# A change to a kernel

A Trainium2 kernel in raw Bass. Each change is traced through the code before it is run; then its result is given, and at the end why.

## The inputs

From the reference program:

~~~python
D_MODEL = 1024
BATCH = 1
SEQ = 1024
DEPTH = 1
CHUNK = 64
EPS = 1e-6
SSD_HEADS = 16
SSD_HEAD_DIM = 64
SSD_INNER = SSD_HEADS * SSD_HEAD_DIM
SSD_GROUPS = 4
SSD_HPG = SSD_HEADS // SSD_GROUPS
SSD_STATE = 128
SSD_CONV = 4
SSD_CONV_CH = SSD_INNER + 2 * SSD_GROUPS * SSD_STATE
HG_HEADS = 8
HG_KDIM = 128
HG_VDIM = 128
HG_K = HG_HEADS * HG_KDIM
HG_V = HG_HEADS * HG_VDIM
MIX_WIDTH = SSD_INNER + HG_V
IN_SIZES = (SSD_INNER, SSD_CONV_CH, SSD_HEADS, HG_K, HG_K, HG_V, HG_V)
IN_COLS = SSD_INNER + SSD_CONV_CH + SSD_HEADS + 2 * HG_K + 2 * HG_V
PEER_HEADS = 8
PEER_KEYS = 128
PEER_EXPERTS = PEER_KEYS * PEER_KEYS
PEER_TOPK = 16
PEER_QDIM = 256
PEER_HALF = PEER_QDIM // 2
PEER_BLOCK = 128
kernel_name = "hymba_ssd_hgrn2_peer_block"
_drawn_inputs = setup_inputs
def setup_inputs(seed: int = 0) -> dict:
    key = jax.random.key(seed)
    ks = jax.random.split(key, 20)
    f32 = jnp.float32
    nrm = lambda k, shape, sc: jax.random.normal(k, shape, f32) * sc
    dt0 = jnp.exp(jax.random.uniform(ks[4], (DEPTH, SSD_HEADS), f32, np.log(1e-3), np.log(1e-1)))
    return {
        "x": nrm(ks[0], (BATCH, SEQ, D_MODEL), 1.0),
        "ln_mix_w": 1.0 + nrm(ks[1], (DEPTH, D_MODEL), 0.05),
        "w_in": nrm(ks[2], (DEPTH, D_MODEL, IN_COLS), D_MODEL ** -0.5),
        "conv_w": nrm(ks[3], (DEPTH, SSD_CONV, SSD_CONV_CH), SSD_CONV ** -0.5),
        "conv_b": nrm(ks[5], (DEPTH, SSD_CONV_CH), 0.02),
        "dt_bias": dt0 + jnp.log(-jnp.expm1(-dt0)),
        "a_log": jnp.log(jax.random.uniform(ks[6], (DEPTH, SSD_HEADS), f32, 1.0, 16.0)),
        "d_skip": 1.0 + nrm(ks[7], (DEPTH, SSD_HEADS), 0.1),
        "ssd_norm_w": 1.0 + nrm(ks[8], (DEPTH, SSD_INNER), 0.05),
        "lb_logits": 1.0 + nrm(ks[9], (DEPTH + 1, HG_K), 0.1),
        "hg_norm_w": 1.0 + nrm(ks[10], (DEPTH, HG_V), 0.05),
        "w_out": nrm(ks[11], (DEPTH, MIX_WIDTH, D_MODEL), MIX_WIDTH ** -0.5),
        "ln_ffn_w": 1.0 + nrm(ks[12], (DEPTH, D_MODEL), 0.05),
        "w_query": nrm(ks[13], (DEPTH, D_MODEL, PEER_HEADS * PEER_QDIM), D_MODEL ** -0.5),
        "sub_keys": nrm(ks[14], (DEPTH, PEER_HEADS, 2, PEER_KEYS, PEER_HALF), PEER_HALF ** -0.5),
        "u_table": nrm(ks[15], (DEPTH, PEER_EXPERTS, D_MODEL), D_MODEL ** -0.5),
        "v_table": nrm(ks[16], (DEPTH, PEER_EXPERTS, D_MODEL), 0.5),
        "ln_final_w": 1.0 + nrm(ks[17], (D_MODEL,), 0.05),
    }
def setup_inputs(seed=0):
    import zlib
    import numpy as np
    out = dict(_drawn_inputs(seed))
    spreads = {}
    factors = {'lb_logits': 4.035}
    for name, (base, spread) in spreads.items():
        noise = np.random.default_rng([zlib.crc32(name.encode()), seed]).standard_normal(out[name].shape)
        drawn = base * np.exp(spread * noise) if base else spread * noise
        out[name] = __import__('jax').numpy.asarray(drawn.astype(out[name].dtype))
    for name, factor in factors.items():
        out[name] = (out[name] * factor).astype(out[name].dtype)
    return out
~~~

## The kernel

This version passes the check below. Parts that the changes do not touch are left out, as marked.

~~~python
from contextlib import ExitStack
import concourse.bass as bass
from concourse import mybir
ALU = mybir.AluOpType
ACT = mybir.ActivationFunctionType
AX = mybir.AxisListType
F32 = mybir.dt.float32
U32 = mybir.dt.uint32
P = 128
SEQ, D = 1024, 1024
NB = SEQ // P
KT = D // P
EPS = 1e-6
HALF, HC = SEQ // 2, NB // 2
# ... lines 15 to 19 left out
SSD_PARTS = [slice(i * P, (i + 1) * P) for i in range(CT)] + [slice(CT * P, SSD_COLS)]
# ... lines 21 to 25 left out
HG_PARTS = [slice(0, P), slice(P, 2 * P), slice(2 * P, HG_COLS)]
# ... lines 27 to 31 left out
PH, TOPK, KEYS = 8, 16, 128
GRID = [(0, 1, 16), (1, 2, 8), (2, 4, 5), (4, 8, 3), (8, 16, 1)]
NCAND = sum((j - i) * m for i, j, m in GRID)
WQ, WKEYS = KT * 2 * P, 2 * KEYS
WK = WQ + WKEYS
DB = NB // 2
DU, GU = PH * DB, PH * (NB - DB)
# ... lines 39 to 41 left out
NG = KEYS // GE
SLOTS = 2 * GE
UT = 3
PAIRS = GU * TOPK // 2
ROWS = GU * TOPK
UNIT = TOPK // 2
# ... lines 48 to 54 stand in the diff
    return slice(c * P, (c + 1) * P)
class Own:
    def __init__(self, eng, sem, per=0):
        self.eng, self.sem, self.per, self.base, self.n = eng, sem, per, 0, 0
    def at(self, i):
        self.base, self.n = i * self.per, 0
# ... lines 61 to 69 left out
    def wait(self):
        self.eng.wait_ge(self.sem, past(self.base + self.n))
# ... lines 72 to 78 left out
def constants(nc, pool, C, filled, cut, ident_ready):
    nc.gpsimd.memset(C["ident"][:], 0.0).then_inc(filled, 1)
    pool.wait_ge(filled, 1)
    nc.gpsimd.affine_select(out=C["ident"][:], in_=C["ident"][:], compare_op=ALU.not_equal, fill=1.0,
                            base=0, pattern=[[-1, P]], channel_multiplier=1).then_inc(ident_ready, 1)
# ... lines 84 to 89 left out
    nc.gpsimd.affine_select(out=C["tri"][:], in_=C["tri"][:], compare_op=ALU.is_ge, fill=0.0,
                            base=0, pattern=[[1, P]], channel_multiplier=-1)
    nc.gpsimd.affine_select(out=C["below"][:], in_=C["below"][:], compare_op=ALU.is_ge, fill=1.0e30,
                            base=0, pattern=[[1, P]], channel_multiplier=-1)
    nc.gpsimd.affine_select(out=C["reset"][:].rearrange("p (c l) -> p c l", l=P),
                            in_=C["reset"][:].rearrange("p (c l) -> p c l", l=P),
                            compare_op=ALU.is_gt, fill=0.0,
                            base=0, pattern=[[0, NB], [1, P]], channel_multiplier=0)
    n = 0
    for j in range(LEVELS):
        h = P >> (j + 1)
        m = C["lmask"][:, j, :].rearrange("p (q two r) -> p q two r", two=2, r=h)
# ... lines 102 to 110 left out
    nc.gpsimd.affine_select(out=C["lmask"][:, LEVELS, :], in_=C["lmask"][:, LEVELS, :],
                            compare_op=ALU.is_equal, fill=0.0,
                            base=0, pattern=[[-1, P]], channel_multiplier=1).then_inc(cut, 1)
    pool.wait_ge(cut, n + 1)
def input_norm(nc, x, ln_w, w_ssd, C, hnT, w_group, group_in):
    with ExitStack() as ctx:
        def sb(name, shape, dt=F32):
            return ctx.enter_context(nc.sbuf_tensor("nrm_" + name, shape, dt))
# ... lines 119 to 122 left out
        def sem(name):
            primed.append(plain_sem(name))
            return primed[-1]
# ... lines 126 to 170 left out
        def _(dve):
            for half in range(2):
                hb = slice(HC * half, HC * (half + 1))
                dve.wait_ge(squared, past(HC * (half + 1)))
                nc.vector.tensor_scalar(ss[:, hb], ss[:, hb], 1.0 / D, EPS, ALU.mult, ALU.add).then_inc(meaned, 1)
# ... lines 176 to 202 left out
class Heads:
    def __init__(self, nc, ctx, first, hw):
        def sb(name, shape, dt=F32):
            return ctx.enter_context(nc.sbuf_tensor("head_" + name, shape, dt))
        self.primed = []
        def plain_sem(name):
            return ctx.enter_context(nc.semaphore("head_" + name))
        def sem(name):
            self.primed.append(plain_sem(name))
            return self.primed[-1]
# ... lines 213 to 230 left out
    def second(self, nc, ctx):
        def sb(name, shape):
            return ctx.enter_context(nc.sbuf_tensor("head_" + name, shape, F32))
# ... lines 234 to 258 left out
def heads_dve(nc, dve, prep, H, u, half, part, reset, raw_v):
# ... lines 260 to 263 left out
    def spans(js):
        for j in js:
            h = P >> (j + 1)
            gv, wv = halves(G, j), halves(W[:, j, :], j)
            at = gv[:, :, 0, h - 1:h].to_broadcast([P, HALF // (2 * h), h])
            nc.vector.tensor_tensor(wv[:, :, 0, :], at, gv[:, :, 0, :], ALU.subtract)
            nc.vector.tensor_tensor(wv[:, :, 1, :], gv[:, :, 1, :], at, ALU.subtract).then_inc(H.span, 1)
# ... lines 271 to 277 left out
    if part == 0:
# ... lines 279 to 281 left out
        nc.vector.tensor_scalar(k, G, -1.0, 1.0, ALU.mult, ALU.add).then_inc(H.gate_ready, 1)
        nc.vector.tensor_copy(H.v[half][:], raw_v).then_inc(H.v_ready, 1)
    elif part == 1:
        dve.wait_ge(H.gate_logged, past(n + 1))
        nc.vector.tensor_tensor_scan(G, reset, G, 0.0, ALU.mult, ALU.add).then_inc(H.summed, 1)
        dve.wait_ge(H.summed, past(n + 1))
        spans(range(EARLY_LEVELS))
    elif part == 2:
        spans(range(EARLY_LEVELS, LEVELS))
        gc = G.rearrange("p (c l) -> p c l", l=P)
        nc.vector.tensor_tensor(ke.rearrange("p (c l) -> p c l", l=P),
                                gc[:, :, P - 1:P].to_broadcast([P, HC, P]), gc, ALU.subtract).then_inc(H.span, 1)
# ... lines 294 to 301 left out
def ssd(nc, w, w_in, w_ssd, par, w_hg, lb_logits, C, hnT, Y, spent, hw, H):
    with ExitStack() as ctx:
        def sb(name, shape, dt=F32):
            return ctx.enter_context(nc.sbuf_tensor("ssd_" + name, shape, dt))
        primed = []
        def plain_sem(name):
            return ctx.enter_context(nc.semaphore("ssd_" + name))
        def sem(name):
            primed.append(plain_sem(name))
            return primed[-1]
        def psum(name, shape):
            return ctx.enter_context(nc.psum_tensor("ssd_" + name, shape, F32))
# ... lines 314 to 540 left out
        def _(dve):
# ... lines 542 to 545 left out
            def prepare(u, half, part):
# ... lines 547 to 563 left out
                if part == 0:
                    prep.at(n)
                    dve.wait_ge(piece_out, past((n + 1) * SSD_PIECES))
                    nc.vector.tensor_tensor(step5[:, 0], rawz[:, hb, XW:XW + HPG], per_head(pu[:, DTB:DTB + HPG]),
                                            ALU.add).then_inc(dt_raw, 1)
                    convolve(0)
                    dve.wait_ge(dt_exp, past(2 * n + 2))
                    nc.vector.tensor_scalar(step5[:, 2], step5[:, 1], 1.0, None, ALU.add).then_inc(dt_onep, 1)
# ... lines 572 to 600 left out
            def body(u, last):
                pu = pr[:, bass.ds(u, 1), :].rearrange("p o c -> p (o c)")
                for c in range(NB):
# ... lines 604 to 640 left out
                    ins = nc.vector.tensor_tensor(state[:], state[:],
                                                  ps_state[:, 0:XW].rearrange("p (r d) -> p r d", r=HPG), ALU.add)
# ... lines 643 to 646 left out
                    own.done(nc.vector.tensor_tensor(y[:], y[:], ps_y[:, 1], ALU.add))
                    own.done(nc.vector.tensor_tensor(y[:], y[:], skip[:], ALU.add))
                    own.done(nc.vector.tensor_tensor(
                        Y[:, c, bass.ds(u * XW, XW)], y[:].rearrange("p r d -> p (r d)"), zs[:, c, :], ALU.mult))
# ... lines 651 to 657 left out
def hgrn(nc, w_hg, C, hnT, Y, osq, ysq, sel, sel_zeroed, H):
    with ExitStack() as ctx:
        def sb(name, shape, dt=F32):
            return ctx.enter_context(nc.sbuf_tensor("hg_" + name, shape, dt))
        primed = []
        def plain_sem(name):
            return ctx.enter_context(nc.semaphore("hg_" + name))
        def sem(name):
            primed.append(plain_sem(name))
            return primed[-1]
        def psum(name, shape):
            return ctx.enter_context(nc.psum_tensor("hg_" + name, shape, F32))
# ... lines 670 to 675 left out
        ss = sb("ss", [P, NB])
        masked = sb("masked", [P, LEVELS + 1, P])
        att = sb("att", [P, P])
        att2 = sb("att2", [P, P])
# ... lines 680 to 686 stand in the diff
        ps_turn2 = psum("ps_turn2", [P, 512])
        ps_o = psum("ps_o", [P, 512])
        ps_state = psum("ps_state", [P, 512])
# ... lines 690 to 707 left out
        def _(sp):
            prime(sp, primed)
            with sp.Fori(2, HEADS) as u:
                for i, part in enumerate(HG_PARTS):
                    sp.wait_ge(piece_made, past(u * 2 * HG_PIECES - (HG_PIECES - i - 1 if i < 2 else 0)))
                    sp.dma_start(w[:, :, part], w_hg[bass.ds(u, 1), :, :, part].rearrange("o p k c -> p (o k) c")
                                 ).then_inc(H.w_in[i], 16)
        @block.gpsimd
        def _(pool):
            nc.gpsimd.memset(zero[:], 0.0).then_inc(zero_ready, 1)
            pool.wait_ge(sel_zeroed, 16 * (P // SELB))
# ... lines 719 to 776 left out
        def _(act):
# ... lines 778 to 791 left out
            def prepare(n, half, part):
# ... lines 793 to 796 left out
                hb, ht = slice(half * HC, (half + 1) * HC), slice(half * HALF, (half + 1) * HALF)
# ... lines 798 to 825 left out
                            act.wait_ge(y_squared, past(b))
                            nc.scalar.activation(raw_f[:], Y[:, b, 0:D], ACT.Square,
                                                 accum_out=ysq[:, b:b + 1]).then_inc(y_squared, 1)
# ... lines 829 to 836 stand in the diff
            heads(act, body)
        @block.vector
        def _(dve):
# ... lines 840 to 847 left out
            def attend(u, c, lag):
# ... lines 849 to 852 left out
                for j in range(LEVELS):
                    h = P >> (j + 1)
                    def right(ap):
                        return ap[:, j, :].rearrange("p (b two h) -> p b two h", two=2, h=h)[:, :, 1, :]
# ... lines 857 to 862 left out
                nc.vector.tensor_reduce((att2 if lag and c % 2 else att)[:], masked[:].rearrange("p j l -> p l j"), AX.X,
                                        ALU.add).then_inc(att_ready, 1)
            def advance(u, c):
# ... lines 866 to 869 left out
                if c < NB - 1:
                    dve.wait_ge(state_ready, past(u * NB + c + 1))
                    nc.vector.scalar_tensor_tensor(out=state[:], in0=state[:], scalar=H.gend[:, c:c + 1],
                                                   in1=ps_state[:, 0:P], op0=ALU.mult,
                                                   op1=ALU.add).then_inc(state_ready, 1)
                nc.vector.tensor_tensor(Y[:, c, bass.ds(D + u * P, P)], ps_o[:, 0:P], H.gs[half][:, c % HC, :],
                                        ALU.mult).then_inc(o_gated, 1)
            def body(u, last):
# ... lines 878 to 893 left out
                nc.vector.tensor_scalar(osq[:, :, bass.ds(u, 1)].rearrange("p c o -> p (c o)"), ss[:], 1.0, None,
# ... lines 895 to 897 left out
def need(eng, sem, count):
    if count > 0:
        eng.wait_ge(sem, count)
class Route:
    def __init__(self, nc, ctx):
        def sb(name, shape, dt=F32):
            return ctx.enter_context(nc.sbuf_tensor("route_" + name, shape, dt))
        def sem(name):
            return ctx.enter_context(nc.semaphore("route_" + name))
        self.ut = sb("ut", [P, 2, KT, P])
# ... lines 908 to 910 left out
        self.sc = sb("sc", [P, 2, 2, KEYS])
        self.sc2 = sb("sc2", [P, 2, KEYS])
        self.ti = sb("ti", [P, 2, 2, TOPK])
        self.ix = sb("ix", [P, 2, TOPK], U32)
        self.ce = sb("ce", [P, 2, NCAND])
        self.cand2 = sb("cand2", [P, NCAND])
        self.best = sb("best", [P, TOPK])
        self.place = sb("place", [P, TOPK], U32)
        self.placef = sb("placef", [P, TOPK])
# ... lines 920 to 925 stand in the diff
        self.picks = [flat[:, i * DB * P:(i + 1) * DB * P] for i in range(4)]
        self.wq_in, self.keys_in = [sem("wq_in0"), sem("wq_in1")], [sem("keys_in0"), sem("keys_in1")]
        self.q_made, self.q_out, self.scores_made, self.scores_out, self.picked = (
            sem("q_made"), sem("q_out"), sem("scores_made"), sem("scores_out"), sem("picked"))
        self.best_ready, self.gates_ready, self.routed, self.gated = (
            sem("best_ready"), sem("gates_ready"), sem("routed"), sem("gated"))
        self.scattered = sem("scattered")
D_CHOSEN, D_GATE, D_FIRST, D_SECOND = range(4)
def unit_block(n):
    return n // (2 * PH) * 2 + n % 2
def unit_head(n):
    return n // 2 % PH
def route_keys(nc, dve, own, R, n):
# ... lines 939 to 955 left out
    own.now(nc.vector.tensor_scalar(R.ti[:, 1, 0, :], R.ti[:, 1, 0, :], float(KEYS), None, ALU.mult))
def route_pairs(nc, dve, own, R, n):
    at = 0
    for i, j, m in GRID:
        r = j - i
        rows, keys = R.ti[:, :, 0, i:j], R.ti[:, :, 1, 0:m]
        to = R.ce[:, :, at:at + r * m]
        if r == 1:
            rows = rows.to_broadcast([P, 2, m])
        elif m == 1:
            keys = keys.to_broadcast([P, 2, r])
        else:
            to = to.rearrange("p a (r m) -> p a r m", m=m)
            rows = rows.unsqueeze(3).to_broadcast([P, 2, r, m])
            keys = keys.unsqueeze(2).to_broadcast([P, 2, r, m])
        ins = nc.vector.tensor_tensor(to, rows, keys, ALU.add)
        at += r * m
# ... lines 973 to 981 left out
def route_experts(nc, dve, own, R, n, chosen):
    own.now(nc.vector.tensor_tensor(R.hit[:], R.count[:, 0:NCAND].unsqueeze(1).to_broadcast([P, TOPK, NCAND]),
                                    R.placef[:].unsqueeze(2).to_broadcast([P, TOPK, NCAND]), ALU.is_equal))
    own.now(nc.vector.tensor_tensor(R.hit[:], R.hit[:], R.ce[:, 1, :].unsqueeze(1).to_broadcast([P, TOPK, NCAND]),
                                    ALU.mult))
    return nc.vector.tensor_reduce(chosen, R.hit[:], AX.X, ALU.add)
def route_gates(nc, dve, own, R, n, gate):
# ... lines 989 to 994 stand in the diff
    def step(self, ins):
        ins.then_inc(self.sem, 1)
        self.n += 1
    def hold(self):
        self.eng.wait_ge(self.sem, self.n)
    def now(self, ins):
        self.step(ins)
        self.hold()
def mix_out(nc, x, w_out, mix_w, ffn_w, w_route, sel, sel_zeroed, C, Y, osq, ysq, xnT, R):
    with ExitStack() as ctx:
        def sb(name, shape, dt=F32):
            return ctx.enter_context(nc.sbuf_tensor("mo_" + name, shape, dt))
        primed = []
        def plain_sem(name):
            return ctx.enter_context(nc.semaphore("mo_" + name))
        def sem(name):
            primed.append(plain_sem(name))
            return primed[-1]
        def psum(name, shape):
            return ctx.enter_context(nc.psum_tensor("mo_" + name, shape, F32))
        w = sb("w", [P, MT, D])
        mw = sb("mw", [P, MT])
        fw = R.ut[:].rearrange("p s k c -> p (s k c)")[:, 2 * DB * P:2 * DB * P + D]
        yT = sb("yT", [P, MT, P])
        ss = sb("ss", [P, NB])
# ... lines 1020 to 1030 stand in the diff
        ps_x = psum("ps_x", [P, 4, P])
        ps_q = psum("ps_q", [P, 2, 2, 2 * P])
        ps_s = psum("ps_s", [P, 2, 2, KEYS])
        GRP = 4
        NG = MT // GRP
        EARLY, LATE = [0, 1], [2, 3]
        HEADS_IN = [[], [], [0, 1, 2], [3, 4, 5], [6, 7, 8], [9, 10, 11], [12, 13, 14], [15]]
# ... lines 1038 to 1054 left out
        def _(sp):
# ... lines 1056 to 1058 left out
            for g in range(NG):
                ks = slice(g * GRP, (g + 1) * GRP)
                sp.dma_start(w[:, ks, :], w_out[:, ks, :]).then_inc(w_in[g], 16)
            def load_queries(i):
                need(sp, R.q_made, i - 1)
                sp.dma_start(wk_of[i % 2][:, 0:WQ], w_route[i % PH, :, 0:WQ]).then_inc(R.wq_in[i % 2], 16)
            def load_keys(i):
                need(sp, R.scores_made, i - 1)
                sp.dma_start(wk_of[i % 2][:, WQ:WK], w_route[i % PH, :, WQ:WK]).then_inc(R.keys_in[i % 2], 16)
# ... lines 1068 to 1074 left out
            for b in range(NB):
                now, late = HEADS_IN[b], late_head(b - 1)
                if late is not None and late + 2 <= DS:
                    load_keys(late + 2)
# ... lines 1079 to 1090 left out
        def _(pe):
# ... lines 1092 to 1118 left out
            def query(i):
                pe.wait_ge(R.wq_in[i % 2], 16 * (i // 2 + 1))
                need(pe, R.q_out, i - 1)
                pe.wait_ge(x_out, 4 * (i // PH + 1))
# ... lines 1123 to 1140 left out
            for b in range(NB):
                now, late = HEADS_IN[b], late_head(b - 1)
# ... lines 1143 to 1171 left out
        def _(act):
# ... lines 1173 to 1193 left out
            def gates(n):
# ... lines 1195 to 1201 left out
            for b in range(NB):
                now, late = HEADS_IN[b], late_head(b - 1)
                if late is not None:
                    score_out(late)
                    gates(2 * late - 1)
                if 1 <= b <= DB:
# ... lines 1208 to 1214 left out
                if late is not None:
                    gates(2 * late)
                if 3 <= b <= DB:
# ... lines 1218 to 1220 left out
                if late is not None:
                    gates(2 * late + 1)
# ... lines 1223 to 1229 left out
                if now:
                    gates(2 * now[0])
                act.wait_ge(h_meaned, past(b + 1))
                nc.scalar.activation(rs[:, b:b + 1], ss[:, b:b + 1], ACT.Sqrt).then_inc(h_rooted, 1)
                if len(now) == 3:
                    gates(2 * now[0] + 1)
                    score_out(now[1])
                    query_out(now[2])
                    gates(2 * now[1])
            for b in range(DB, DB + 2):
# ... lines 1240 to 1242 left out
            gates(DU - 1)
            score_out(DS)
        @block.gpsimd
        def _(pool):
            nc.gpsimd.iota(count_u[:], pattern=[[1, KEYS]], base=0, channel_multiplier=0)
            nc.gpsimd.iota(base_u[:], pattern=[[0, 1]], base=0, channel_multiplier=1).then_inc(counted, 1)
            pool.wait_ge(inverse, past(2))
            for b in range(NB):
                hb = Y[:, b, D:MIX].rearrange("p (h d) -> p h d", h=HEADS)
# ... lines 1252 to 1276 stand in the diff
                route_keys(nc, dve, own, R, n)
                if n > 0:
                    gate_of(n - 1)
                route_pairs(nc, dve, own, R, n)
# ... lines 1281 to 1292 stand in the diff
            nc.vector.tensor_scalar(ysq[:], ysq[:], 1.0 / D, EPS, ALU.mult, ALU.add).then_inc(meaned, 1)
            dve.wait_ge(rooted, past(2))
            nc.vector.reciprocal(osq[:], osq[:]).then_inc(inverse, 1)
            nc.vector.reciprocal(ysq[:], ysq[:]).then_inc(inverse, 1)
            dve.wait_ge(inverse, past(2))
            scale_y(0)
# ... lines 1299 to 1307 stand in the diff
                dve.wait_ge(product, past(b + 1))
                nc.vector.tensor_tensor(Y[:, b, 0:D], ps_h[:].rearrange("p a c -> p (a c)"), xr,
                                        ALU.add).then_inc(h_ready, 1)
# ... lines 1311 to 1315 left out
                nc.vector.tensor_scalar(ss[:, b:b + 1], ss[:, b:b + 1], 1.0 / D, EPS, ALU.mult,
                                        ALU.add).then_inc(h_meaned, 1)
# ... lines 1318 to 1328 left out
def peer(nc, w_route, u_cols, v_cols, u_rows, v_rows, fin_w, sel, C, Y, hnT, R, out):
    with ExitStack() as ctx:
        def sb(name, shape, dt=F32):
            return ctx.enter_context(nc.sbuf_tensor("peer_" + name, shape, dt))
        def sem(name):
            return ctx.enter_context(nc.semaphore("peer_" + name))
        def psum(name, shape):
            return ctx.enter_context(nc.psum_tensor("peer_" + name, shape, F32))
# ... lines 1337 to 1341 left out
        chosen = sb("chosen", [P, TOPK])
        first_key = sb("first_key", [P, MB * P], U32)
        pickedT = sb("pickedT", [P, 2, 4, P])
        index = sb("index", [P, 4, TOPK], U32)
        gate = sb("gate", [P, 4, TOPK])
# ... lines 1347 to 1352 left out
        ps_s = psum("ps_s", [P, 2, 2, KEYS])
# ... lines 1354 to 1358 left out
        ut, wk, qs, xg, picks = [R.ut[:, 0], R.ut[:, 1], ut2[:]], R.wk, R.qs, R.xg, R.picks
# ... lines 1360 to 1363 left out
        Q = KEYS // 2 * SELB // 4
# ... lines 1365 to 1369 left out
        def row_block(r):
            return DB + r // (2 * PH * TOPK) * 2 + r // TOPK % 2
        def ht(e, tb=None):
            s = e % GE
            cut = slice(0, 512) if tb is None else cols(tb)
# ... lines 1375 to 1377 left out
        def m_tile(e):
            return mt[:, e // 2 % 2, :].rearrange("p (q two t) -> p q two t", two=2, t=SELB)[:, :, e % 2, :]
        fw_in = sem("fw_in")
        split_done, pick_turned, pick_out = sem("split_done"), sem("pick_turned"), sem("pick_out")
# ... lines 1382 to 1385 left out
        u_in, m_in, v_in = ([sem(f"u_in{i}") for i in range(UT)], [sem(f"m_in{i}") for i in range(2)],
# ... lines 1387 to 1393 left out
        written, dve_own = sem("written"), sem("dve_own")
        od = out.rearrange("o (b p) d -> p (o b) d", p=P)
        block = ctx.enter_context(nc.Block())
# ... lines 1397 to 1404 stand in the diff
        def stage_parts(i):
            return 4 if i == 2 else 1
        def weights_in(i):
            return 16 * (DS // 2 + i - DS)
        FINISH_SLOT = (GU - 4) * UNIT + 2
        def output(i):
            return i % DB, i // DB
        def finish_order(f):
            return DB + f if f < NB - DB else f - (NB - DB)
        FINISH_IN_LOOP = 2
        TURN_AT = 2 * PH - 4
# ... lines 1416 to 1423 left out
        def _(sp):
            sp.dma_start(wk[:, 0:WQ], w_route[1, :, 0:WQ]).then_inc(R.wq_in[1], 16)
            sp.dma_start(wk[:, WQ:WK], w_route[1, :, WQ:WK]).then_inc(R.keys_in[1], 16)
# ... lines 1427 to 1435 stand in the diff
                for i in range(parts):
                    bs = slice(i * 4 // parts, (i + 1) * 4 // parts)
# ... lines 1438 to 1443 stand in the diff
            for g in range(NG):
                for e in range(g * GE + UT, min((g + 1) * GE + UT, KEYS)):
                    sp.wait_ge(s_made, e - UT + 1)
                    sp.dma_start(ut[e % UT], u_cols[e]).then_inc(u_in[e % UT], 16)
                    if e == (g + 1) * GE - 1:
                        need(sp, o_made, g * GE)
# ... lines 1450 to 1455 left out
        def _(pool):
            def u_row(r):
                pool.wait_ge(R.routed, DU + r // TOPK + 1)
                need(pool, dot_done, r - RING + 1)
                pool.indirect_dma_start(ur[:, r % RING, :], None, u_rows,
                                        bass.IndirectOffsetOnAxis(ap=index[:, r // TOPK % 4, r % TOPK:r % TOPK + 1], axis=0)
                                        ).then_inc(got_u[r % RING], 16)
            def v_row(r):
                pool.wait_ge(R.routed, DU + r // TOPK + 1)
                need(pool, comb_done, r - RING + 1)
# ... lines 1466 to 1471 stand in the diff
            for r in range(RING):
                v_row(r)
            for p in range(PAIRS):
# ... lines 1475 to 1481 left out
        def _(pe):
            def query(i):
                pe.wait_ge(R.wq_in[1], weights_in(i))
                need(pe, R.q_out, i)
                need(pe, x_out, 4 * ((i - DS) // PH))
# ... lines 1487 to 1491 left out
            def score(i):
                pe.wait_ge(R.q_out, i + 1)
                need(pe, R.scores_out, i)
# ... lines 1495 to 1500 left out
            def turn_x(r):
                b, part = DB + 2 + r // 2, r % 2
                need(pe, x_out, r)
                pe.wait_ge(pick_out, MB)
# ... lines 1505 to 1508 left out
            def turn_picks(b):
                pe.wait_ge(split_done, 1)
                need(pe, pick_out, b)
                for i, part in enumerate((D_FIRST, D_SECOND, D_GATE)):
                    mm = nc.tensor.transpose(ps_t[:, i, :], picks[part][:, cols(DB - MB + b)], C["ident"][:])
                mm.then_inc(pick_turned, 1)
# ... lines 1515 to 1522 stand in the diff
                need(pe, staged, 2 * (j - 1))
                for q in range(4):
                    mm = nc.tensor.matmul(ps_o[:, j % 2, q * P:(q + 1) * P], hot_a[j % 2][:, q, :], hot_b[j % 2][:, q, :],
# ... lines 1526 to 1528 left out
            for slot in range(PAIRS):
# ... lines 1530 to 1538 left out
                if s < GE:
                    e = g * GE + s
                    pe.wait_ge(u_in[e % UT], 16 * (e // UT + 1))
                    need(pe, gelu_done, e - 1)
                    for k in range(KT):
                        mm = nc.tensor.matmul(ps_d[:, e % 2, :], ut[e % UT][:, k, :], xT[:, k, :],
                                              start=(k == 0), stop=(k == KT - 1))
                    mm.then_inc(s_made, 1)
                else:
# ... lines 1548 to 1551 left out
                    need(pe, o_added, o - OB + 1)
# ... lines 1553 to 1560 left out
        def _(act):
# ... lines 1562 to 1569 left out
            def gates(n):
# ... lines 1571 to 1573 left out
            def x_copy(r):
                act.wait_ge(x_turned, r + 1)
                act.wait_ge(R.q_made, DS + PH)
                nc.scalar.activation(xg[:, r % 2 * 4:(r % 2 + 1) * 4, cols(r // 2)], ps_t[:],
                                     ACT.Copy).then_inc(x_out, 1)
            def pick_copy(b):
                act.wait_ge(pick_turned, b + 1)
                need(act, sel_made, (b - 1) * (P // 4))
                nc.scalar.activation(pickedT[:, b % 2, 0:3], ps_t[:, 0:3, :], ACT.Copy)
                nc.scalar.activation(pickedT[:, b % 2, 3], ps_t[:, 2, :], ACT.Copy, scale=-1.0).then_inc(pick_out, 1)
            def hot_last(j):
                b, t = j // (P // 4), j % (P // 4) * 4 + 3
                act.wait_ge(pick_out, b + 1)
                need(act, sel_made, j - 1)
# ... lines 1588 to 1593 left out
            def place_out(j, hh):
                x = j // PER_BATCH * 2 + hh
                t = j % PER_BATCH * 4
                if j % PER_BATCH == 0:
                    need(act, sel_out[x % 4], 16 * stage_parts(x % 4) * (x // 4))
# ... lines 1599 to 1602 left out
                if x % 4 == 2:
                    nc.scalar.activation(to.rearrange("p b (i t) -> p b i t", t=SELB)[:, :, :, t:t + 4],
                                         source.rearrange("p q (b i) -> p b i q", b=4), ACT.Copy).then_inc(staged, 1)
                else:
                    nc.scalar.activation(to.rearrange("p b (i t) -> p (b i) t", t=SELB)[:, :, t:t + 4],
                                         source.rearrange("p q i -> p i q"), ACT.Copy).then_inc(staged, 1)
            def gelu(e):
                act.wait_ge(s_made, e + 1)
                need(act, o_made, e // GE * GE)
# ... lines 1612 to 1614 left out
            def hidden(p):
                m, c = p // UNIT, 2 * (p % 4)
                act.wait_ge(dot_done, 2 * p + 2)
                act.wait_ge(R.gated, DU + m + 1)
                need(act, comb_done, 2 * (p - 3))
                nc.scalar.activation(act_out[:, c:c + 2], dots[:, c:c + 2], ACT.Gelu).then_inc(activated, 1)
                act.wait_ge(activated, p + 1)
                for j in range(2):
                    k = 2 * (p % UNIT) + j
                    nc.scalar.activation(hid[:, c + j:c + j + 1], act_out[:, c + j:c + j + 1], ACT.Copy,
# ... lines 1625 to 1630 stand in the diff
                act.dma_start(mt[:, r % 2, :], sel[:, r].rearrange("a q two t -> a (q two t)")).then_inc(m_in[r % 2], 16)
            def square(f):
                b = finish_order(f)
                if b < DB:
                    act.wait_ge(o_added, (NG - 1) * GE + DB + b + 1)
                    act.wait_ge(o_made, NG * GE)
                else:
                    act.wait_ge(comb_done, 2 * PH * TOPK * ((b - DB) // 2 + 1))
# ... lines 1639 to 1645 left out
                act.wait_ge(f_normed, f + 1)
                act.dma_start(od[:, b, :], Y[:, b, D:MIX]).then_inc(written, 16)
            pick_copy(0)
            pick_copy(1)
# ... lines 1650 to 1657 stand in the diff
                place_out(j, 1)
                if j in ROUTE_AT:
                    gates(DU + ROUTE_AT.index(j))
            load_sel(0)
            load_sel(1)
            for slot in range(PAIRS):
# ... lines 1664 to 1673 left out
                if n < UNITS and sl == 5:
                    gates(n)
                if i is not None and sl == score_at(m) + (1 if m > 0 else 0):
                    score_out(i)
                if i is not None and sl == score_at(m) + 2:
                    act.wait_ge(R.scores_made, i + 1)
                    if i + 1 < STEPS:
                        act.dma_start(wk[:, 0:WQ], w_route[(i + 1) % PH, :, 0:WQ]).then_inc(R.wq_in[1], 16)
                        act.dma_start(wk[:, WQ:WK], w_route[(i + 1) % PH, :, WQ:WK]).then_inc(R.keys_in[1], 16)
                    else:
                        act.dma_start(fw, fin_w).then_inc(fw_in, 16)
                if 1 <= s <= GE and s % 2 == 0 and g * GE + s + 2 < KEYS:
                    load_sel((g * GE + s + 2) // 2)
                for f in range(FINISH_IN_LOOP):
                    at = FINISH_SLOT
                    if slot == at + 1:
                        square(f)
                    if slot == at + 2:
                        root(f)
                    if slot == at + 5:
# ... lines 1694 to 1701 left out
        def _(dve):
            own = OwnAll(dve, dve_own)
            def experts(n):
                own.now(route_experts(nc, dve, own, R, n, chosen[:]))
                nc.vector.tensor_copy(index[:, (n - DU) % 4, :], chosen[:]).then_inc(R.routed, 1)
# ... lines 1707 to 1719 left out
            def dense(q):
# ... lines 1721 to 1728 left out
                else:
# ... lines 1730 to 1734 left out
                    nc.vector.tensor_tensor(hb, hb, ps_o[:, o % OB, :], ALU.add).then_inc(o_added, 1)
# ... lines 1736 to 1742 left out
            def combine(r):
# ... lines 1744 to 1749 left out
                nc.vector.scalar_tensor_tensor(out=hb, in0=vr[:, s, :], scalar=hid[:, c:c + 1], in1=hb,
                                               op0=ALU.mult, op1=ALU.add).then_inc(comb_done, 1)
            def mean(f):
                dve.wait_ge(f_squared, f + 1)
                nc.vector.tensor_scalar(fss[:, f:f + 1], fss[:, f:f + 1], 1.0 / D, EPS, ALU.mult,
                                        ALU.add).then_inc(f_meaned, 1)
# ... lines 1756 to 1779 left out
            for slot in range(PAIRS + 1):
# ... lines 1781 to 1795 left out
                for f in range(FINISH_IN_LOOP):
                    at = FINISH_SLOT
# ... lines 1798 to 1807 left out
def block_program(nc, x, ln_w, w_ssd, par, w_hg, lb_logits, w_out, mix_w, ffn_w, w_route, u_cols, v_cols, u_rows, v_rows,
                  fin_w, sel, out):
    with ExitStack() as ctx:
# ... lines 1811 to 1815 left out
        sel_zeroed = ctx.enter_context(nc.semaphore("sel_zeroed"))
# ... lines 1817 to 1825 left out
        R = Route(nc, ctx)
# ... lines 1827 to 1866 left out
def kernel(**inputs):
# ... lines 1868 to 1875 left out
    sel = nc.dram_tensor("sel", [KEYS, KEYS // 2, DB * P // SELB, 2, SELB], F32).ap()
    block_program(nc, sel=sel, out=out, **args)
    r = run_bass_kernel_spmd(nc, [{"in_" + n: a for n, a in arrays.items()}], core_ids=[0])
    return r.results[0]["out_0"]
~~~

## The check

Each version is built for the chip and then run in the instruction-level simulator with its race detector on. The run must end, and the outputs must be finite and agree with the reference within bounds. A version can fail by a data race, a semaphore race, a deadlock, NaN or inf, wrong values, a read of memory that it has not written, or a refusal by the build. The simulator fills memory that was never written with NaN and refuses most reads of bytes that still belong to an earlier tile.

## Change 1, to the kernel above

~~~diff
--- before.py
+++ after.py
@@ -48,7 +48,10 @@
 RING = 5
 OB = 3
 SELB = 64
-MB = DB - 1
+AB = 2
+MB = DB - AB
+ADDED = AB * PH
+LATE_ADDED = 4
 PAIR = 2 * DB * P
 LOW = -3.0e38
 def cols(c):
@@ -680,7 +683,7 @@
         ken = sb("ken", [P, P])
         ken2 = sb("ken2", [P, P])
         state = sb("state", [P, P])
-        zero = sb("zero", [P, 2 * P])
+        zero = sb("zero", [P, AB * 2 * P])
         ps_piece = psum("ps_piece", [P, 2, 512])
         ps_att = psum("ps_att", [P, LEVELS + 1, P])
         ps_turn = psum("ps_turn", [P, 512])
@@ -829,8 +832,8 @@
             act.wait_ge(zero_ready, 1)
             for part in range(P // SELB):
                 pairs = slice(part * KEYS // 4, (part + 1) * KEYS // 4)
-                act.dma_start(sel[:, pairs, 0:P // SELB].rearrange("a i q two t -> a i (q two t)"),
-                              zero[:].unsqueeze(1).to_broadcast([P, KEYS // 4, 2 * P])).then_inc(sel_zeroed, 16)
+                act.dma_start(sel[:, pairs, 0:AB * P // SELB].rearrange("a i q two t -> a i (q two t)"),
+                              zero[:].unsqueeze(1).to_broadcast([P, KEYS // 4, AB * 2 * P])).then_inc(sel_zeroed, 16)
             act.sem_inc(piece_out, HG_PIECES)
             for p in range(HG_PIECES):
                 first_out(1, p)
@@ -920,6 +923,7 @@
         self.count = sb("count", [P, KEYS])
         self.hit = sb("hit", [P, TOPK, NCAND])
         self.neg = sb("neg", [P, 1])
+        self.late_index = sb("late_index", [P, LATE_ADDED, TOPK], U32)
         self.gx = sb("gx", [P, TOPK])
         self.gsum = sb("gsum", [P, 1])
         flat = self.ut[:].rearrange("p s k c -> p (s k c)")
@@ -989,6 +993,18 @@
     dve.wait_ge(R.gates_ready, n + 1)
     own.now(nc.vector.reciprocal(R.gsum[:], R.gsum[:]))
     nc.vector.tensor_scalar(gate, R.gx[:], R.gsum[:], None, ALU.mult).then_inc(R.gated, 1)
+def pick_place(n):
+    at = unit_block(n) * P + unit_head(n) * TOPK
+    return slice(at, at + TOPK)
+def add_gates(nc, pool, R, sel, n, index):
+    pool.wait_ge(R.routed, n + 1)
+    pool.wait_ge(R.gated, n + 1)
+    need(pool, R.scattered, 16 * TOPK * (n - 1))
+    gates = R.picks[D_GATE][:, pick_place(n)]
+    for k in range(TOPK):
+        pool.indirect_dma_start(sel.rearrange("a i q two (t o) -> (a i q two t) o", o=1),
+                                bass.IndirectOffsetOnAxis(ap=index[:, k:k + 1], axis=0),
+                                gates[:, k:k + 1], None, compute_op=ALU.add).then_inc(R.scattered, 16)
 class OwnAll:
     def __init__(self, eng, sem):
         self.eng, self.sem, self.n = eng, sem, 0
@@ -1020,11 +1036,11 @@
         rs = sb("rs", [P, NB])
         count_u = sb("count_u", [P, KEYS], U32)
         base_u = sb("base_u", [P, 1], U32)
-        base = sb("base", [P, 1])
+        base = sb("base", [P, AB])
         chosen = sb("chosen", [P, TOPK])
         half_u = sb("half_u", [P, TOPK], U32)
         half_f = sb("half_f", [P, TOPK])
-        sel_index = sb("sel_index", [P, PH, TOPK], U32)
+        sel_index = sb("sel_index", [P, ADDED - LATE_ADDED, TOPK], U32)
         ps_y = psum("ps_y", [P, 4, P])
         ps_y2 = psum("ps_y2", [P, 4, P])
         ps_h = psum("ps_h", [P, 2, 512])
@@ -1252,25 +1268,17 @@
                 nc.gpsimd.tensor_tensor(hb, hb, osq[:, b, :].unsqueeze(2).to_broadcast([P, HEADS, P]),
                                         ALU.mult).then_inc(ys_copied, 1)
             pool.wait_ge(sel_zeroed, 16 * (P // SELB))
-            for h in range(PH):
-                pool.wait_ge(R.routed, 2 * h + 1)
-                pool.wait_ge(R.gated, 2 * h + 1)
-                need(pool, R.scattered, 16 * TOPK * h)
-                for k in range(TOPK):
-                    pool.indirect_dma_start(sel.rearrange("a i q two (t o) -> (a i q two t) o", o=1),
-                                            bass.IndirectOffsetOnAxis(ap=sel_index[:, h, k:k + 1], axis=0),
-                                            R.picks[D_GATE][:, h * TOPK + k:h * TOPK + k + 1], None,
-                                            compute_op=ALU.add).then_inc(R.scattered, 16)
-            pool.wait_ge(R.scattered, 16 * TOPK * PH)
+            for n in range(ADDED - LATE_ADDED):
+                add_gates(nc, pool, R, sel, n, sel_index[:, n, :])
         @block.vector
         def _(dve):
             own = OwnAll(dve, dve_own)
             def scale_y(b):
                 nc.vector.tensor_scalar(Y[:, b, 0:D], Y[:, b, 0:D], ysq[:, b:b + 1], None, ALU.mult
                                         ).then_inc(ys_scaled, 1)
-            def pick_place(n):
-                at = unit_block(n) * P + unit_head(n) * TOPK
-                return slice(at, at + TOPK)
+            def index_of(n):
+                late = n - (ADDED - LATE_ADDED)
+                return R.late_index[:, late, :] if late >= 0 else sel_index[:, n, :]
             def gate_of(n):
                 route_gates(nc, dve, own, R, n, R.picks[D_GATE][:, pick_place(n)])
             def route(n):
@@ -1281,12 +1289,12 @@
                 if unit_block(n) < DB - MB:
                     own.now(route_experts(nc, dve, own, R, n, chosen[:]))
                     own.step(nc.vector.tensor_scalar(half_u[:], chosen[:], 0.5, -0.25, ALU.mult, ALU.add))
-                    nc.vector.tensor_scalar(chosen[:], chosen[:], float(SELB), base[:], ALU.mult, ALU.add)
+                    nc.vector.tensor_scalar(chosen[:], chosen[:], float(SELB), base[:, n % 2:n % 2 + 1], ALU.mult, ALU.add)
                     own.hold()
                     own.now(nc.vector.tensor_copy(half_f[:], half_u[:]))
                     own.now(nc.vector.scalar_tensor_tensor(out=chosen[:], in0=half_f[:], scalar=float(PAIR - 2 * SELB),
                                                            in1=chosen[:], op0=ALU.mult, op1=ALU.add))
-                    nc.vector.tensor_copy(sel_index[:, unit_head(n), :], chosen[:]).then_inc(R.routed, 1)
+                    nc.vector.tensor_copy(index_of(n), chosen[:]).then_inc(R.routed, 1)
                 else:
                     route_experts(nc, dve, own, R, n, R.picks[D_CHOSEN][:, pick_place(n)]).then_inc(R.routed, 1)
             nc.vector.tensor_scalar(osq[:], osq[:], 1.0 / P, EPS, ALU.mult, ALU.add).then_inc(meaned, 1)
@@ -1299,9 +1307,10 @@
             scale_y(1)
             dve.wait_ge(counted, 1)
             own.now(nc.vector.tensor_copy(R.count[:], count_u[:]))
-            own.now(nc.vector.tensor_copy(base[:], base_u[:]))
-            own.now(nc.vector.tensor_scalar(base[SELB:P, :], base[SELB:P, :], float(SELB), None,
+            own.now(nc.vector.tensor_copy(base[:, 0:1], base_u[:]))
+            own.now(nc.vector.tensor_scalar(base[SELB:P, 0:1], base[SELB:P, 0:1], float(SELB), None,
                                             ALU.add))
+            own.now(nc.vector.tensor_scalar(base[:, 1:2], base[:, 0:1], float(2 * P), None, ALU.add))
             for b in range(NB):
                 now = HEADS_IN[b]
                 dve.wait_ge(x_in, (b + 1) * 16)
@@ -1397,8 +1406,7 @@
         M_GROUPS = MB * P // 4
         PER_BATCH = SELB // 4
         HALVES = 2 * MB * P // SELB
-        LATE_PICKS = {40: 2}
-        ROUTE_AT = (24, 60)
+        ROUTE_AT = (16, 40)
         END = PAIRS
         def sel_stores(i):
             return 16 * stage_parts(i) * ((HALVES - 1 - i) // 4 + 1)
@@ -1427,9 +1435,7 @@
             for x in range(HALVES):
                 batch, hh = x // 2, x % 2
                 if x == HALVES - 2:
-                    sp.wait_ge(pick_turned, MB)
-                    for e in range(UT):
-                        sp.dma_start(ut[e], u_cols[e]).then_inc(u_in[e], 16)
+                    sp.dma_start(ut[2], u_cols[2]).then_inc(u_in[2], 16)
                 sp.wait_ge(staged, 2 * (PER_BATCH * (batch + 1) - 1) + hh + 1)
                 to = sel[:, hh * 32:(hh + 1) * 32, (DB - MB) * P // SELB + batch].rearrange("a i two t -> a i (two t)")
                 parts = stage_parts(x % 4)
@@ -1438,6 +1444,10 @@
                     sp.dma_start(to[:, i * 32 // parts:(i + 1) * 32 // parts, :],
                                  stage[x % 4][:, bs, :].rearrange("p g (i f) -> p (g i) f", f=2 * SELB)
                                  ).then_inc(sel_out[x % 4], 16)
+            sp.wait_ge(pick_turned, MB)
+            sp.wait_ge(R.scattered, 16 * TOPK * ADDED)
+            for e in range(2):
+                sp.dma_start(ut[e], u_cols[e]).then_inc(u_in[e], 16)
             for i in range(2):
                 sp.wait_ge(sel_out[i], sel_stores(i))
             sp.dma_start(va[:], v_cols[0, 0]).then_inc(v_in[0], 16)
@@ -1466,6 +1476,8 @@
                 pool.indirect_dma_start(vr[:, r % RING, :], None, v_rows,
                                         bass.IndirectOffsetOnAxis(ap=index[:, r // TOPK % 4, r % TOPK:r % TOPK + 1], axis=0)
                                         ).then_inc(got_v[r % RING], 16)
+            for n in range(ADDED - LATE_ADDED, ADDED):
+                add_gates(nc, pool, R, sel, n, R.late_index[:, n - (ADDED - LATE_ADDED), :])
             for r in range(RING):
                 u_row(r)
             pool.wait_ge(sel_out[3], sel_stores(3))
@@ -1515,8 +1527,6 @@
             turn_picks(0)
             turn_picks(1)
             for j in range(M_GROUPS):
-                if j in LATE_PICKS:
-                    turn_picks(LATE_PICKS[j])
                 pe.wait_ge(hot_a_ready, j + 1)
                 pe.wait_ge(hot_b_ready, j + 1)
                 pe.wait_ge(last_ready, j + 1)
@@ -1625,6 +1635,7 @@
                                          scale=gate[:, m % 4, k:k + 1]).then_inc(hid_done, 1)
             def load_sel(r):
                 if r < 2:
+                    act.wait_ge(R.scattered, 16 * TOPK * ADDED)
                     for i in range(4):
                         act.wait_ge(sel_out[i], sel_stores(i))
                 need(act, h_made, 2 * (r - 1))
@@ -1650,8 +1661,6 @@
             hot_last(0)
             hot_last(1)
             for j in range(M_GROUPS):
-                if j in LATE_PICKS:
-                    pick_copy(LATE_PICKS[j])
                 place_out(j, 0)
                 if j + 2 < M_GROUPS:
                     hot_last(j + 2)
~~~

### Trace

1. Hunks, in order.
- Constants: `AB = 2`, `MB = 2` (was 3), `ADDED = 16`, `LATE_ADDED = 4`.
- `zero` goes from 256 to 512 columns. The zeroing DMA covers q 0:4 of `sel` and still adds 16 to `sel_zeroed` per part.
- `R.late_index` is [P, 4, 16] U32.
- Module-level `pick_place` and `add_gates` are new. The latter waits on `routed`, `gated` and `scattered`, and issues 16 accumulating indirect DMAs.
- `base` becomes [P, 2] and `sel_index` [P, 12, 16].
- Pool in `mix_out`: units 0..11 through `add_gates`; the final `scattered` wait goes.
- DVE: `index_of`, a base column by `n % 2`, and setup of base column 1.
- `LATE_PICKS` goes; `ROUTE_AT` becomes (16, 40).
- SP: `ut[2]` loads early; `ut[0]` and `ut[1]` load after the stores, behind `scattered`.
- Pool in `peer`: units 12..15. ACT: a `scattered` wait in `load_sel`; late pick copies go.

2. Which units take the add path? `unit_block(n) = n // 32 * 2`-style arithmetic must use 2·PH = 16: `n // 16 * 2 + n % 2`. Units 0..15 alternate blocks 0 and 1, heads 0,0,1,1,…,7,7. Units 16..31 give blocks 2 and 3. `unit_block(n) < DB - MB` is `< 2`, so exactly n < 16 = `ADDED`.

3. Index arithmetic. `sel` strides are a 65536, i 1024, q 128, two 64, t 1. With chosen = a·128 + key, half = chosen // 2, and chosen·64 = half·128 + two·64. Adding half·(1024 − 128) gives half·1024 + two·64. Block 0 base is p for p < 64 and p + 64 above, which is q 0 or 1. Block 1 adds `float(2 * P)` = 256, which is two q steps. The largest index is below 2^23, exact in fp32. `own.now` orders column 0 before column 1 reads it.

4. Zeroing. q 0:4 times two times t is 4·2·64 = 512, matching `AB * 2 * P`. Parts cover pairs 0:32 and 32:64. `pool.wait_ge(sel_zeroed, 16 * (P // SELB))` = 32 is the full count, so every add follows every zero. The memset covers `zero[:]` before `zero_ready`.

5. Store path. HALVES = 2·2·128/64 = 8, so batch is 0..3 and q is 4..7, disjoint from the adds' q 0..3. M_GROUPS = 64 and PER_BATCH = 16; the last store waits `staged` ≥ 2·63 + 2 = 128, all groups. `sel_stores(i)` gives two stores for each slot. `turn_picks(0)` and `(1)` turn blocks 2 and 3, so `pick_turned` reaches MB = 2 without the deleted late turn. `hot_last` uses b = j // 32, at most 1. This closes.

6. Do early loads overwrite gates still being scattered? `picks[D_GATE]` is flat columns 512..1023, inside `ut[0]`. The loads of `ut[0]` and `ut[1]` now follow `sp.wait_ge(R.scattered, 16 * TOPK * ADDED)` = 4096, the total of all 256 DMAs. That guards them. `ut[2]` is `ut2`, outside `R.ut`; aliases of its storage, if any, are not printed.

7. Can the new waits hang? In `peer` Pool issues units 12..15 first. Their `routed` and `gated` counts come from the `mix_out` loop, where HEADS_IN reaches head 15, unit 31. Nothing there depends on `u_in` or `load_sel`, so 4096 is reachable before both consumers. No cycle appears in the printed lines.

8. The wait inside `add_gates`: `need(pool, R.scattered, 16 * TOPK * (n - 1))`. The removed form waited 256·h before head h, the full count of everything issued. By hand:
- n = 0 and n = 1: thresholds −256 and 0, both skipped. 512 counts are in flight.
- n = 2: threshold 256, with 512 issued.
- n = 8: threshold 1792, with 2048 issued.
- n = 15: threshold 3584, with 3840 issued.

Units n − 2 and n share a block, so one token may pick the same expert from two heads, and then both add to one element of `sel`. The wait must therefore mean that unit n − 2 has landed.

9. Does it mean that? At n = 2, unit 0 and unit 1 both increment `scattered`. Suppose 15 of unit 0's DMAs finish (240), and of its last DMA and one of unit 1's the faster engines have added 8 each (16). The count is 256, the wait passes, and one DMA of unit 0 is outstanding. All are Pool-issued, but the Trainium skill's DMA page denies completion order to DMAs of one issuer: the 16 engines finish independently, and it reports exactly this shared-semaphore wait passing early, filled by a later DMA's increments.

10. Is there another line that orders unit 0 before unit 2? The `routed` and `gated` waits follow DVE, which does not wait on `scattered` in any printed line. Pool issue order does not order completion. No line closes it. Two effects follow: a wait that different increments can satisfy, and possibly a lost addition where two heads picked the same expert, since the same page says an accumulate reads its destination and writes later.

11. In the printed code most other DMA streams with several transfers in flight have a semaphore per slot: `got_u[r % RING]`, `w_in[g]`, `u_in[e % UT]`, `sel_out[x % 4]`. The `scattered` wait, which takes only part of the count in flight, is the exception after this change.

12. Lifetime of `sel_index`. Unit 11 waits only for 256·10, and the final full wait in `mix_out` is gone, so units 10 and 11 may be in flight when the scope ends. Their gates and destination survive; their index tile is scope-local. Whether the block's end drains DMAs or the indices are consumed at issue is not printed, so this stays a secondary suspicion.

13. Space. Growth is 1 KiB for `zero`, 256 bytes for `late_index`, 260 for `sel_index` and `base`; `first_key` shrinks by 512. The total cannot be formed.

14. Weighing. Indices, zeroing, bounds and consumer waits close. The partial-count wait on `scattered`, first met at n = 2, is unclosed and recurs for every later unit. The pattern is present on every schedule, while a lost addition or an index overwrite needs particular timing. The forecast is a semaphore race; the remaining doubt is whether the simulator treats Pool's DMAs as completing in order, in which case the version would pass.

Verdict before the run: it fails with a semaphore race (chance of passing: 36 in 100).

### Result

The version failed with a semaphore race.

~~~text
SemaphoreRace: Pool (I-6249) waits for semaphore $198 route_scattered >= 256, which can be met by Pool (I-6149) (incremented it to 16), Pool (I-6152) (incremented it to 32), Pool (I-6155) (incremented it to 48), Pool (I-6158) (incremented it to 64), Pool (I-6161) (incremented it to 80), Pool (I-6164) (incremented it to 96), Pool (I-6167) (incremented it to 112), Pool (I-6170) (incremented it to 128), Pool (I-6173) (incremented it to 144), Pool (I-6176) (incremented it to 160), Pool (I-6179) (incremented it to 176), Pool (I-6182) (incremented it to 192), Pool (I-6185) (incremented it to 208), Pool (I-6188) (incremented it to 224), Pool (I-6191) (incremented it to 240), Pool (I-6194) (incremented it to 256) and also by Pool (I-6199) (incremented it to 272), Pool (I-6202) (incremented it to 288), Pool (I-6205) (incremented it to 304), Pool (I-6208) (incremented it to 320), Pool (I-6211) (in
~~~

## Trying a fix

Steps 8 and 9 found it: at n = 2, `16 * TOPK * (n - 1)` is the message's 256, while unit 1's increments, 272 upward until the cut, are also pending. The wait must count all n issued units. Step 12's unfinished `sel_index` reads need a closing wait too.

~~~diff
--- before.py
+++ after.py
@@ -1000,5 +1000,5 @@
     pool.wait_ge(R.routed, n + 1)
     pool.wait_ge(R.gated, n + 1)
-    need(pool, R.scattered, 16 * TOPK * (n - 1))
+    need(pool, R.scattered, 16 * TOPK * n)
     gates = R.picks[D_GATE][:, pick_place(n)]
     for k in range(TOPK):
@@ -1271,4 +1271,5 @@
             for n in range(ADDED - LATE_ADDED):
                 add_gates(nc, pool, R, sel, n, sel_index[:, n, :])
+            pool.wait_ge(R.scattered, 16 * TOPK * (ADDED - LATE_ADDED))
         @block.vector
         def _(dve):
~~~

Before unit n exactly 256·n increments are issued, so no later increment can fill the count. The closing wait is 3072, also everything issued, and keeps `sel_index` alive; unit 12 would wait for that total anyway. The consumers still wait for 4096. No semaphore or memory is added and no cycle appears. The overlap of two units is given up. A hidden fault in left-out lines, such as an alias of early-loaded `ut[2]`, is the main remaining risk. Chance of passing: 82 in 100.

The patched version passed the check.

The run confirms that the two waits together pass the check; the patched version was not run on a chip. The first cures the fault but adds more order than needed. "The wait must count all n issued units" holds only while both blocks share one semaphore: unit n needs only unit n - 2 landed, which a semaphore per block could show with one unit of the other block still in flight. The overlap of adjacent units is lost. The `sel_index` wait, said to be needed, rests on unprinted behaviour and was not tested alone.

## Why change 1 failed

The message lists increments of unit 1 that can meet the wait meant for unit 0. The Trainium skill's DMA page gives the reason: DMAs finish independently, and a wait on a semaphore shared by two in flight can pass early. The removed form waited `16 * TOPK * h`, the total issued at that point, so no other increments could stand in.

On hardware the sums in `sel` could come out wrong (this was not run). Units n - 2 and n add to one block of `sel`; if a token picks the same expert in both heads, the page says an accumulate landing between another's read and write is lost.

The trace in hindsight. The forecast before the run was right. Steps 8 and 9 decided it, and their counts hold. The result settles step 14's remaining doubt: the checker does not take Pool's DMAs as finishing in issue order.

Step 12's secondary doubt, about `sel_index`, is not settled: the message does not concern it, and the patched version waits for units 0 to 11 before the scope ends, so its run does not test the doubt. Step 6's aliases of `ut2` and step 12's end of block rested on unprinted lines.

To carry over. When a wait for all earlier DMAs on one semaphore is loosened to allow a group in flight, check whether each of the later group's increments is ordered after the wait or after the increments that the wait counts. If one is ordered after neither, it can help to fill the lower threshold: give each in-flight group its own semaphore and wait for its whole issued count, or keep the full wait and give up the overlap.
